# A change to a kernel

A Trainium2 kernel in raw Bass. Each change is traced through the code before it is run; then its result is given, and at the end why.

## The inputs

From the reference program:

~~~python
D_MODEL = 1024
BATCH = 1
SEQ = 512
DEPTH = 2
GRID_W = 64
CTX_LEN = 256
EPS = 1e-6
POOL_WINDOWS = (2, 4, 8, 16)
POOL_GROUPS = len(POOL_WINDOWS)
POOL_GROUP_DIM = D_MODEL // 8
POOL_WIDTH = POOL_GROUPS * POOL_GROUP_DIM
SGU_HEADS = 4
SGU_HEAD_DIM = D_MODEL // 8
SGU_WIDTH = SGU_HEADS * SGU_HEAD_DIM
CHUNK = 128
AB_IN = 2 * POOL_WIDTH + 3 * SGU_WIDTH
AB_MIX = POOL_WIDTH + SGU_WIDTH
FNET_HEADS = 4
FNET_HEAD_DIM = D_MODEL // 8
FNET_WIDTH = FNET_HEADS * FNET_HEAD_DIM
MLA_HEADS = 8
QK_NOPE = 64
QK_ROPE = 32
V_DIM = 64
Q_LORA = D_MODEL // 4
KV_LORA = D_MODEL // 8
MLA_WIDTH = MLA_HEADS * V_DIM
CD_IN = 2 * FNET_WIDTH + Q_LORA + KV_LORA + QK_ROPE + MLA_WIDTH
CD_MIX = FNET_WIDTH + MLA_WIDTH
ROPE_AXIS = QK_ROPE // 2
ROPE_BASE = 10000.0
Q_BLOCK = 128
ALPHA = (2 * DEPTH) ** 0.25
BETA = (8 * DEPTH) ** -0.25
N_EVEN = (DEPTH + 1) // 2
N_ODD = DEPTH // 2
CHUNK_2 = 64
HEAD_DIM = 64
N_HEADS_TOTAL = D_MODEL // HEAD_DIM
N_HEADS_B = N_HEADS_TOTAL // 4
def setup_inputs(seed=0):
    out = dict(first_inputs(seed))
    for name, value in second_inputs(seed + 1).items():
        if name != "x":
            out[name + "_2"] = value
    return out
def setup_inputs(seed=0):
    import zlib
    import numpy as np
    out = dict(_drawn_inputs(seed))
    spreads = {}
    factors = {'ctx': 8.0,
     'c_ctx': 5.279,
     'ab_b_mod': 8.0,
     'ab_pool_scale': 8.0,
     'ab_sgu_b': 8.0,
     'cd_b_mod': 8.0,
     'cd_q_norm': 8.0,
     'cd_kv_norm': 8.0,
     'cd_w_q_up': 6.632,
     'diff_lambda_k1_2': 8.0,
     'rel_bias_2': 2.681}
    for name, (base, spread) in spreads.items():
        noise = np.random.default_rng([zlib.crc32(name.encode()), seed]).standard_normal(out[name].shape)
        drawn = base * np.exp(spread * noise) if base else spread * noise
        out[name] = __import__('jax').numpy.asarray(drawn.astype(out[name].dtype))
    for name, factor in factors.items():
        out[name] = (out[name] * factor).astype(out[name].dtype)
    return out
~~~

## The kernel

This version passes the check below. Parts that the changes do not touch are left out, as marked.

~~~python
from contextlib import ExitStack
import math
import numpy as np
import concourse.bass as bass
from concourse import mybir
F32 = mybir.dt.float32
F32R = mybir.dt.float32r
ACT = mybir.ActivationFunctionType
ALU = mybir.AluOpType
AX = mybir.AxisListType
P = 128
D = 1024
KT = D // P
L = 512
LC = 256
LA = L + LC
# ... lines 17 to 31 left out
CW = 256
# ... lines 33 to 59 left out
AB_FAST = (2, 3, 8, 9, 4, 5)
AB_ORDER = (((1, "A11", "a"), (6, "S2", "b"), (2, "A12", "a")), ((5, "S1", "c"), (7, "S3", "b"), (3, "S4", "c"), (4, "A22", "b")))
AB_HALF = 384
# ... lines 63 to 87 left out
    def mark(self, event):
        self.count += self.step
        self.values[event] = self.count
        return self.sem, self.step
# ... lines 92 to 102 left out
        self.slots, self.at = list(slots), 0
# ... lines 104 to 112 left out
def weight_plan():
# ... lines 114 to 121 left out
    for ch, columns in enumerate(CD_CHUNKS):
# ... lines 123 to 130 left out
    for layer in range(DEPTH):
        for f in (1, 2):
            if f == 2:
                for c, (_, pieces) in enumerate(MIX_CHUNKS):
# ... lines 135 to 143 left out
def mix_streams():
# ... lines 145 to 147 left out
    for letter, name, items in (("a", "band_scores", bands), ("b", "band_turn", bands), ("d", "diff_scores", diffs),
                                ("e", "diff_weights", diffs), ("f", "diff_turn", diffs)):
        streams[letter] = [(name, i, *item) for i, item in enumerate(items)]
# ... lines 151 to 194 left out
    at = {letter: iter([step for step in steps if engine in MIX_ENGINES[step[0]].split()]) for letter, steps in mix_streams().items()}
    order = [next(at[letter]) for letter in MIX_LETTERS[engine]]
    assert all(next(rest, None) is None for rest in at.values())
# ... lines 198 to 203 left out
def build(nc, A, out):
# ... lines 205 to 209 left out
    with ctx:
        signals = []
        def signal(name, step=1):
            signals.append(Signal(ctx.enter_context(nc.semaphore(name)), step))
            return signals[-1]
        cols_landed, ident_landed = signal("columns_landed", 16), signal("ident_landed", 16)
        x_landed, ctx_landed = [signal(f"x_landed_{i}", 16) for i in range(NT)], signal("ctx_landed", 16)
        ctx_part_landed = [signal(f"ctx_part_landed_{i}", 16) for i in range(4)]
        raw_landed = [signal(f"raw_landed_{i}", 16) for i in range(2)]
        mod_landed = [signal(f"mod_w_landed_{i}", 16) for i in range(8)]
        late_landed = [signal(f"late_mod_landed_{i}", 16) for i in range(3)]
        pool_w_landed, sgu_w_landed, sgu_b_landed = (signal(f"{n}_landed", 16) for n in ("pool_w", "sgu_w", "sgu_b"))
        pre_g_landed = signal("pre_g_landed", 16)
        count_landed, post_g_landed = signal("inv_count_landed", 16), signal("post_g_landed", 16)
        g_row_landed, b_row_landed = signal("g_row_landed", 16), signal("b_row_landed", 16)
        dft_d_landed, dft_l_landed, mla_landed = (signal(f"{n}_landed", 16) for n in ("dft_d", "dft_l", "mla"))
        band_landed, stick_landed = signal("band_bias_landed", 16), signal("stick_consts_landed", 16)
        lam_landed, dist_landed = signal("lambda_consts_landed", 16), signal("distances_landed", 16)
        stored = signal("stored", 16)
        psum_full = signal("psum_full")
        w_hi_made, silu_c_made, mod_row_made = signal("w_hi_made"), signal("silu_c_made"), signal("mod_row_made")
        scaled_act, h_hi_made, ab_kept = signal("scaled_by_act"), signal("h_hi_made"), signal("ab_kept")
# ... lines 232 to 242 left out
        scale_made, part_made, h_lo_made = signal("one_plus_scale_made"), signal("scaled_by_dve"), signal("h_lo_made")
# ... lines 244 to 249 left out
        fast_rounded, fast_first = signal("fast_tokens_rounded"), signal("fast_first_mixed")
        fast_summed, fast_kept, fast_mixed, fast_t = signal("fast_summed"), signal("fast_product_kept"), signal("fast_weights_mixed"), signal("fast_tokens_mixed")
# ... lines 252 to 254 left out
        consts_set, zeroed, pooled = signal("consts_set"), signal("pool_in_zeroed"), signal("pooled")
# ... lines 256 to 291 left out
        ab_stage = sb(stage_scope, "ab_stage", [P, 4 * AB_HALF])
# ... lines 293 to 326 left out
        ctx_scope, ab = ExitStack(), ExitStack()
# ... lines 328 to 339 left out
        inv_cnt = sb(ab, "inv_count", [P, LA])
        pool_w = sb(ab, "pool_w", [P, 4, P])
        u_gated = sb(ab, "u_gated", [P, 4, LA])
        v_norm = sb(ab, "v_norm", [P, 6, BANK])
        t2_scope = ExitStack()
        t2_room = sb(t2_scope, "t2_hi", [P, 4 * AB_HALF], F32R)
# ... lines 346 to 351 stand in the diff
        ab_tail = ExitStack()
        ab_spare = [(sb(ab_tail, "spare_hi", [P, 2048], F32R), sb(ab_tail, "spare_lo", [P, 2048], F32R)) for _ in range(2)]
        ab_g, ab_b = sb(ab_tail, "g_row", [P, D]), sb(ab_tail, "b_row", [P, D])
        ab_tail.close()
# ... lines 356 to 458 left out
        def by_k(room, at, nk=4):
            return room[:, at * AB_HALF:(at + nk) * AB_HALF].rearrange("p (k n) -> p k n", k=nk)
        x_plain = x_first[:, :, :].rearrange("p a b -> p (a b)")
        ab_t_hi = {5: by_k(t_room, 0), 7: by_k(rows_room, 0), 6: by_k(t2_room, 0)}
        ab_t_lo = {5: [by_k(t_room, 4)], 7: [by_k(rows_room, 4)], 6: [by_k(t_room, 8, 2), by_k(rows_room, 8, 2)]}
        ab_t_plain = {5: [by_k(x_plain, 4)], 7: [by_k(rows_plain, 4)], 6: [by_k(x_plain, 8, 2), by_k(rows_plain, 8, 2)]}
        def ab_block(k_half, half_):
            return [t[:, 4 * k_half:4 * k_half + 4, half_ * AB_HALF:(half_ + 1) * AB_HALF] for t in ab_tokens]
# ... lines 467 to 472 left out
        def ab_parts(name):
            slot, n, nk = {"A1": (0, 0, 8), "A11": (0, 0, 4), "A12": (0, 4, 4), "S1": (0, 8, 4), "S2": (0, 12, 4), "S12": (0, 8, 8),
# ... lines 475 to 513 left out
        def weights(key):
            nk, n = shape_of(CHUNK[key])
# ... lines 516 to 537 left out
        def rows_of(hd):
            return slice(32 * ROPE_AT[hd % 4], 32 * ROPE_AT[hd % 4] + 32)
# ... lines 540 to 545 left out
        work_order = [("xs", 0, 0), ("xs", 0, 1), ("xc", 0), ("xs", 1, 0), ("xs", 1, 1), ("xs", 2, 0), ("xs", 2, 1), ("xc", 1), ("xs", 3, 0), ("xs", 3, 1), ("xc", 2), ("xc", 3)]
# ... lines 547 to 553 left out
        work_number = {event: i for i, event in enumerate(work_order)}
        def work_tile(event):
            return work[work_number[event] % 3]
        def work_free(event):
# ... lines 558 to 561 left out
            if was[0] == "stage":
                return fast_summed["ab", len(AB_FAST) - 1, "end"]
# ... lines 564 to 569 left out
            return h_lo_made[was]
# ... lines 571 to 575 left out
        def sync_program(sp):
            loaded = [0]
            def raws_to(end):
                while loaded[0] < min(end + 1, len(PLAN)):
                    c = loaded[0]
                    name, layer, kind, c0, n, _ = PLAN[c]
                    nk, width = shape_of(c)
                    if kind == "rows":
                        src = A[name][layer][c0:c0 + 2 * P, :]
                    elif kind == "latents":
                        src = A[name][layer][c0:c0 + L, LATENTS:LATENTS + LATENT_N]
                    elif kind == "pieces":
                        src = A[name][layer][:, c0[-1][0]:c0[-1][0] + c0[-1][1]]
                    elif name == "ab_w_in":
                        src = None
                    else:
                        src = A[name][layer][:, c0:c0 + n]
                    dst = raw[c % 2][:, 0:nk * width].rearrange("p (k n) -> p k n", k=nk)
                    if c > 1:
                        before = key_of[c - 2]
                        if before[0] == "mod":
                            sp.wait_ge(*psum_full["modp", before[1]])
                        else:
                            sp.wait_ge(*w_lo_made[before])
                    if kind == "pieces" and len(c0) == 2:
                        first_piece = A[name][layer][:, c0[0][0]:c0[0][0] + P]
                        sp.dma_start(dst[:, :, 0:P], first_piece.rearrange("(k p) n -> p k n", p=P)).then_inc(*raw_landed[c % 2].mark(("first", c)))
                        dst = dst[:, :, P:CW]
                    src = A["l_ab_w_in"][c0 // CW].rearrange("p (k n) -> p k n", k=KT) if src is None else src.rearrange("(k p) n -> p k n", p=P)
                    sp.dma_start(dst, src).then_inc(*raw_landed[c % 2].mark(c))
                    loaded[0] += 1
# ... lines 607 to 610 left out
            for p in range(4):
# ... lines 612 to 614 left out
                if p == 0:
                    raws_to(1)
                for c in ((0,), (), (1,), (2, 3))[p]:
                    at = slice(2 * c * LC, (2 * c + 2) * LC)
# ... lines 619 to 625 left out
            def late(m):
                s = m % 3 if m < 12 else 0
                before = 8 + m - (1 if m > 12 else 3)
                sp.wait_ge(*psum_full["modp", before + (before < 20 and not before % 2) if m > 2 else 7])
# ... lines 630 to 637 stand in the diff
            sp.dma_start(pool_w[:, :, :], A["ab_pool_w"][0].rearrange("g c d -> c g d")).then_inc(*pool_w_landed.mark("all"))
            late(3)
            late(4)
            raws_to(4)
            late(5)
            late(6)
            late(7)
# ... lines 645 to 662 stand in the diff
            sp.dma_start(sgu_b[:, :, :], A["ab_sgu_b"][0].partition_broadcast(P)).then_inc(*sgu_b_landed.mark("all"))
            raws_to(CHUNK["ab_out", 0] + 2)
            plain_tokens()
            raws_to(CHUNK["ab_out", 0] + 3)
            sp.wait_ge(*h_lo_made["sgu", 3, 1])
            sp.dma_start(ab_g[:, :], A["ab_ln_g"][0].partition_broadcast(P)).then_inc(*g_row_landed.mark("ab"))
            sp.dma_start(ab_b[:, :], A["ab_ln_b"][0].partition_broadcast(P)).then_inc(*b_row_landed.mark("ab"))
            raws_to(CHUNK["cd_in", 0] + 5)
# ... lines 671 to 676 left out
            for i in range(4):
                if i == 2:
                    raws_to(CHUNK["cd_in", 0] + 6)
# ... lines 680 to 685 left out
            raws_to(CHUNK["cd_in", 0] + 6)
# ... lines 687 to 690 left out
            raws_to(CHUNK["cd", 0] + 5)
            sp.wait_ge(*h_lo_made["attn", NT - 1])
            sp.dma_start(cd_g[:, :], A["cd_ln_g"][0].partition_broadcast(P)).then_inc(*g_row_landed.mark("cd"))
            sp.dma_start(cd_b[:, :], A["cd_ln_b"][0].partition_broadcast(P)).then_inc(*b_row_landed.mark("cd"))
            sp.dma_start(pre_g[:, :], A["ffn1_pre_g_2"][0].partition_broadcast(P)).then_inc(*pre_g_landed.mark("cd"))
            def gains(s, layer):
                g = A["mix_post_g_2"] if s[0] == "mix" else A[f"ffn{s[1]}_post_g_2"]
                sp.dma_start(post_g[:, :], g[layer].partition_broadcast(P)).then_inc(*post_g_landed.mark(s))
                if s[0] == "mix":
                    sp.wait_ge(*psum_full["bv", s, 4 * NT - 1])
                if s != ("ffn", 2, DEPTH - 1):
# ... lines 702 to 704 left out
                    sp.dma_start(pre_g[:, :], after.partition_broadcast(P)).then_inc(*pre_g_landed.mark(s))
            before = None
            for layer in range(DEPTH):
                for s in (("ffn", 1, layer), ("mix", layer), ("ffn", 2, layer)):
                    begin = CHUNK["mix_in", layer, 0] if s[0] == "mix" else CHUNK["gate", s[1], layer, 0]
                    if s[0] == "ffn":
                        raws_to(begin + 4)
                        sp.wait_ge(*residual["scaled", before or "cd", NT - 1])
                        gains(s, layer)
                    if s[0] == "mix":
                        raws_to(begin + 3)
                        sp.wait_ge(*psum_full["y", before, NT - 1])
                        sp.dma_start(band_bias[:, :, :], A["l_band_bias"][layer].rearrange("h q k -> q h k")).then_inc(*band_landed.mark(layer))
                        sp.dma_start(far[:, :], A["l_far_bias"][layer].partition_broadcast(P)).then_inc(*band_landed.mark(layer))
# ... lines 719 to 721 left out
                        raws_to(begin + 4)
                        sp.dma_start(sub_g[:, :], A["diff_subln_g_2"][layer].partition_broadcast(P)).then_inc(*lam_landed.mark(layer))
                        for i, name in enumerate(("q1", "k1", "q2", "k2")):
                            sp.dma_start(lam[:, i, :], A[f"diff_lambda_{name}_2"][layer].partition_broadcast(P)).then_inc(*lam_landed.mark(layer))
                        raws_to(CHUNK[s, 3])
                        sp.wait_ge(*weighed["sum", s, 4 * NT - 1])
                        gains(s, layer)
                    before = s
            raws_to(len(PLAN))
# ... lines 731 to 737 left out
        def tensor_program(pe):
# ... lines 739 to 862 left out
            def values_part(p):
# ... lines 864 to 866 left out
                for k in (2 * p, 2 * p + 1):
                    pe.wait_ge(*h_lo_made["xs", p, k % 2])
# ... lines 869 to 874 left out
            def ctx_values_part(p):
                w = weights(("ab_in", 6))
                pe.wait_ge(*h_lo_made["xc", p])
# ... lines 878 to 957 left out
            def fast_products(q, part):
                key, banks = fast_ab[q], fast_banks.setdefault(q, {})
                for product, name, to in AB_ORDER[part]:
# ... lines 961 to 976 left out
                    if q == 0 and product > 3:
                        pe.wait_ge(*fast_t["ab", "lo", product])
# ... lines 979 to 1025 left out
            def ab_ready(k):
                pe.wait_ge(*h_lo_made[("pool", k, 0) if k < 4 else ("sgu", k - 4, 0)])
# ... lines 1028 to 1487 left out
        def scalar_program(act):
# ... lines 1489 to 1499 left out
            def split_hi(key):
                c = CHUNK[key]
                nk, n = shape_of(c)
# ... lines 1503 to 1658 left out
            def tokens_rounded():
                act.wait_ge(*fast_t["ab", "mixed"])
                for product in (6, 5, 7):
                    for i, plain in enumerate(ab_t_plain[product]):
                        nk = 4 // len(ab_t_plain[product])
# ... lines 1664 to 1674 left out
            def first_sums(q):
                key = fast_ab[q]
                act.wait_ge(*fast_first[key])
                hi, _, plain = ab_parts("S12")
# ... lines 1679 to 1682 left out
            def fast_first_half(q):
# ... lines 1684 to 1689 left out
                hi, _, plain = ab_parts("S34")
# ... lines 1691 to 1876 left out
            def ffn(f, layer, before, more):
# ... lines 1878 to 1888 left out
                def hi_blocks(key, name):
                    if name == "A1":
                        act.wait_ge(*raw_landed[CHUNK[key] % 2][CHUNK[key]])
                        act.wait_ge(*psum_full["used", slot_before[key]])
                        dst = w_split[slot_of[key]][0][:, 0:2 * L].rearrange("p (k n) -> p k n", k=KT)
                        src = raw[CHUNK[key] % 2][:, :].rearrange("p (k n) -> p k n", k=KT)[:, :, 0:P]
                    else:
                        dst, src = fast_weights(key, "A22")[0], fast_block(key, 1, 1)
                    act.activation(dst, src, ACT.Copy).then_inc(*w_hi_made.mark((key, name)))
                def hi_mixed(key, name):
                    act.wait_ge(*(fast_first if name in ("S1", "S2") else fast_mixed)[key, name])
                    dst, _, src = fast_weights(key, name)
                    act.activation(dst, src, ACT.Copy).then_inc(*w_hi_made.mark((key, name)))
# ... lines 1902 to 1915 left out
                act.wait_ge(*fast_t["mixed", s])
                for i in range(4):
                    act.activation(t_hi[:, i, :, :], t_plain[:, i, :, :], ACT.Copy).then_inc(*fast_rounded.mark((s, i)))
# ... lines 1919 to 1958 left out
            def mixing(layer, before):
                s = ("mix", layer)
                def put(c0, half_, off, n):
                    dst, scale = feature[c0]
# ... lines 1963 to 2068 left out
        def vector_program(dve):
            def split_lo(key):
                c = CHUNK[key]
                nk, n = shape_of(c)
                hi, lo = split_tiles(key)
                dve.wait_ge(*w_hi_made[key])
                dve.tensor_tensor(lo[:, 0:nk * n], raw[c % 2][:, 0:nk * n], hi[:, 0:nk * n].bitcast(F32),
                                  ALU.subtract).then_inc(*w_lo_made.mark(key))
# ... lines 2077 to 2079 left out
            def split_first(key, rest):
# ... lines 2081 to 2083 left out
                dve.tensor_tensor(lo[:, at], raw[c % 2][:, at], hi[:, at].bitcast(F32),
                                  ALU.subtract).then_inc(*w_lo_made.mark(key if rest else (key, "first")))
            def split_columns(key, j):
# ... lines 2087 to 2089 left out
                dve.tensor_tensor(lo, whole, hi.bitcast(F32), ALU.subtract).then_inc(*w_lo_made.mark(key if j else (key, "first")))
            def split_piece(c, i):
# ... lines 2092 to 2095 left out
                dve.tensor_tensor(lo[:, at], raw[CHUNK[key] % 2][:, at], hi[:, at].bitcast(F32),
                                  ALU.subtract).then_inc(*w_lo_made.mark(key if i == 3 else (key, i)))
            def split_lo_of(event, o, src, hi):
                dve.wait_ge(*h_hi_made[event])
                dve.tensor_tensor(o, src, hi.bitcast(F32), ALU.subtract).then_inc(*h_lo_made.mark(event))
# ... lines 2101 to 2103 left out
            def mod_turn(n):
                dst, name, ch = mods(n)
# ... lines 2106 to 2112 left out
                m.then_inc(*mod_made.mark(("sum", n)))
                freed[event] = mod_made["sum", n]
                dve.wait_ge(*mod_made["sum", n])
                dve.tensor_tensor(out_, out_, col(name, 2 * ch, 2).unsqueeze(2).broadcast_to([P, 2, 2]), ALU.add).then_inc(*mod_made.mark(n))
            def late_turns(numbers):
                dst, name, ch = mods(numbers[0])
# ... lines 2119 to 2123 left out
                m.then_inc(*mod_made.mark(("sum", numbers[-1])))
                freed[event] = mod_made["sum", numbers[-1]]
                dve.wait_ge(*mod_made["sum", numbers[-1]])
                dve.tensor_tensor(dst[:, at, :], dst[:, at, :], col(name, 2 * ch, n).unsqueeze(2).broadcast_to([P, n, 2]), ALU.add).then_inc(
                    *mod_made.mark(numbers[-1]))
            def turn(kind, t, hi, lo, off, scale, shift):
# ... lines 2130 to 2136 left out
                m.then_inc(*part_made.mark(("sum", event)))
                freed[event] = part_made["sum", event]
                dve.wait_ge(*part_made["sum", event])
# ... lines 2140 to 2143 left out
            def layer_norm(s, t, tile, grow, g_row):
# ... lines 2145 to 2171 left out
                if s == "cd":
# ... lines 2173 to 2175 left out
                    dve.scalar_tensor_tensor(out=tile, in0=tile, scalar=stat("ln", i, 12, 13), in1=g_row[:, :], op0=ALU.subtract,
# ... lines 2177 to 2195 left out
            def turn_lo(s, t):
                for h in range(2):
                    event = ("rt", s, t, h)
                    ks, at = slice(4 * h, 4 * h + 4), slice(t * P, (t + 1) * P)
                    split_lo_of(event, main_lo[:, ks, at], full(event).rearrange("p (k n) -> p k n", k=4), main_hi[:, ks, at])
                    freed[event] = h_lo_made[event]
            def last_add(t):
                dve.wait_ge(*residual["x", LAST, t - 1])
                for h in range(2):
                    sl = slice(h * BANK, (h + 1) * BANK)
# ... lines 2206 to 2209 left out
                for h in range(2):
                    sl = slice(h * BANK, (h + 1) * BANK)
                    dve.scalar_tensor_tensor(out=X[:, t, sl], in0=wide[0][:, sl], scalar=stat("rms", t, 2, 3), in1=X[:, t, sl], op0=ALU.mult,
                                             op1=ALU.add).then_inc(*residual.mark(("x", LAST, t, h)))
            def residual_add(s, t):
# ... lines 2215 to 2218 left out
                if t == 0:
                    dve.wait_ge(*post_g_landed[s])
# ... lines 2221 to 2227 left out
            def down(s, nk, sink, more=True, split_ff=None):
                first_chunk, chunks = CHUNK[s, 0], nk // 2
# ... lines 2230 to 2254 left out
            def features(p):
# ... lines 2256 to 2258 left out
                dve.tensor_scalar(scale1[:, 2 * p:2 * p + 2, :], mod_ab[:, 8 + 2 * p:10 + 2 * p, :], 1.0, None, ALU.add).then_inc(*scale_made.mark(("ab", p)))
                event, k = ("xs", p, 1), 2 * p + 1
# ... lines 2261 to 2264 left out
                dve.tensor_scalar(w[:, :], x_turned[:, k, :], scale1[:, k, 0:1], mod_ab[:, k, 0:1], ALU.mult, ALU.add).then_inc(*part_made.mark(("sum", event)))
                if p == 0:
                    split_first(("ab_in", 6), False)
                dve.wait_ge(*part_made["sum", event])
                for j in range(2):
                    split_lo_of(("xs", p, j), ab_lo[0][:, 2 * p + j, :], work_tile(("xs", p, j))[:, :], ab_hi[0][:, 2 * p + j, :])
# ... lines 2271 to 2273 left out
                    split_first(("ab_in", 0), True)
                for c in ((0,), (), (1,), (2, 3))[p]:
                    event, ks = ("xc", c), slice(2 * c, 2 * c + 2)
# ... lines 2277 to 2282 stand in the diff
                dve.wait_ge(*psum_full["v", 7, t])
                for i, ps in zip(heads, places):
                    m = dve.bn_stats(stat("v", i, 0, 6), ps)
                m.then_inc(*v_stats.mark((t, 0)))
                dve.wait_ge(*v_stats[t, 0])
                for i in heads:
                    m = dve.bn_aggr(stat("v", i, 6, 8), stat("v", i, 0, 6))
# ... lines 2290 to 2295 stand in the diff
                m.then_inc(*v_normed.mark(t))
                freed["v", 6, t] = freed["v", 7, t] = v_normed[t]
# ... lines 2298 to 2310 stand in the diff
                dve.tensor_tensor(t1, t1, b11, ALU.subtract)
                for i in range(2):
                    at = slice(2 * i, 2 * i + 2)
                    dve.tensor_tensor(t2[i], t3[:, at, :], b11[:, at, :], ALU.add).then_inc(*fast_t.mark(("ab", "T2", i)))
                for i in range(2):
                    at = slice(2 * i, 2 * i + 2)
                    dve.wait_ge(*fast_t["ab", "T2", i])
                    m = dve.tensor_tensor(b21[:, at, :], b21[:, at, :], t2[i], ALU.subtract)
                m.then_inc(*fast_t.mark(("ab", "mixed")))
            def tokens_rest():
                for product in (6, 5, 7):
                    dve.wait_ge(*fast_rounded["ab", product])
                    nk = 4 // len(ab_t_lo[product])
                    for i, (lo, plain) in enumerate(zip(ab_t_lo[product], ab_t_plain[product])):
                        hi = ab_t_hi[product][:, nk * i:nk * i + nk, :]
                        m = dve.tensor_tensor(lo, plain, hi.bitcast(F32), ALU.subtract)
                    m.then_inc(*fast_t.mark(("ab", "lo", product)))
            def last_rest():
                hi, lo = ab_block(0, 1)
                dve.wait_ge(*fast_rounded["ab", 4])
                dve.tensor_tensor(lo, by_k(ab_stage, 0), hi.bitcast(F32), ALU.subtract).then_inc(*fast_t.mark(("ab", "lo", 4)))
            def first_parts(q):
                key = fast_ab[q]
                s1, s2 = (ab_parts(name)[2] for name in ("S1", "S2"))
# ... lines 2335 to 2338 left out
                dve.tensor_tensor(s2, s1, fast_block(key, 0, 0), ALU.subtract).then_inc(*fast_first.mark(key))
# ... lines 2340 to 2342 left out
                dve.tensor_tensor(lo, src, hi.bitcast(F32), ALU.subtract).then_inc(*w_lo_made.mark((key, "A1")))
            def first_rests(q):
                key = fast_ab[q]
                hi, lo, plain = ab_parts("S12")
                dve.wait_ge(*w_hi_made[key, "S12"])
                dve.tensor_tensor(lo, plain, hi.bitcast(F32), ALU.subtract).then_inc(*w_lo_made.mark((key, "S12")))
            def last_parts(q):
# ... lines 2350 to 2352 left out
                dve.tensor_tensor(s4, fast_block(key, 1, 0), fast_block(key, 1, 1), ALU.subtract)
                dve.tensor_tensor(s3, fast_block(key, 0, 0), fast_block(key, 0, 1), ALU.subtract).then_inc(*fast_mixed.mark((key, "S3")))
# ... lines 2355 to 2358 left out
                dve.tensor_tensor(lo, fast_block(key, 1, 1), hi.bitcast(F32), ALU.subtract).then_inc(*w_lo_made.mark((key, "A22")))
                hi, lo, plain = ab_parts("S34")
                dve.wait_ge(*w_hi_made[key, "S34"])
                dve.tensor_tensor(lo, plain, hi.bitcast(F32), ALU.subtract).then_inc(*w_lo_made.mark(key))
            def half_sums(q):
                dve.wait_ge(*fast_kept["ab", q, "5"])
                for name in ("6", "5"):
# ... lines 2366 to 2371 stand in the diff
                dve.wait_ge(*psum_full["fast", "ab", q, 3])
                dve.tensor_tensor(ab_places(q)[0], ab_stages("6"), full(event, AB_HALF), ALU.add).then_inc(*fast_summed.mark(("ab", q, "12")))
                freed[event] = fast_summed["ab", q, "12"]
            def last_block(q):
                times = AB_FAST[q] in (4, 5)
# ... lines 2377 to 2381 left out
                if times:
                    rest = ab_target(q)[:, AB_HALF:]
                    dve.wait_ge(*silu_made["fast", "ab", AB_FAST.index(AB_FAST[q] + 4), "rest"])
                    dve.wait_ge(*fast_summed["ab", q, "21"])
                    dve.tensor_tensor(rest, rest, ab_stage[:, AB_HALF:], ALU.mult).then_inc(*fast_summed.mark(("ab", q, "end")))
            def first_block(q):
                event, at = ("fast", "ab", q, "a"), slice(0, AB_HALF)
                dve.wait_ge(*silu_made["fast", "ab", AB_FAST.index(AB_FAST[q] + 4), "first"])
                dve.wait_ge(*psum_full["fast", "ab", q, 2])
                dve.tensor_tensor(ab_target(q)[:, at], ab_target(q)[:, at], full(event, AB_HALF), ALU.mult).then_inc(*fast_summed.mark(("ab", q, "11")))
                freed[event] = fast_summed["ab", q, "11"]
            def fast_first_half(q):
# ... lines 2394 to 2396 left out
                if AB_FAST[q] in (4, 5):
                    first_block(q)
            def fast_second_half(q):
                half_sums(q)
                if q + 1 < len(AB_FAST):
                    first_parts(q + 1)
                middle_blocks(q)
                if q + 1 < len(AB_FAST):
# ... lines 2405 to 2408 left out
            for step in AB_STEPS:
# ... lines 2410 to 2413 left out
                    split_at(CHUNK["ab_in", step[1]])
                elif kind == "turned":
                    late_turns(step[1:])
                elif kind == "mix":
                    mix_tokens()
                elif kind == "rounded":
                    tokens_rest()
                elif kind == "last_rounded":
                    last_rest()
                elif kind == "first_parts":
                    first_parts(0)
                    first_rests(0)
                elif kind == "fast":
                    (fast_second_half if step[2] else fast_first_half)(step[1])
            def mid_product(event):
                kind, g, r = event
                off, n = RANGES[r]
                w = work_tile(event)[:, 0:n]
                dve.wait_ge(*work_free(event))
                dve.wait_ge(*psum_full[event])
                if kind == "pool":
                    dve.scalar_tensor_tensor(out=w, in0=full(event, n), scalar=col("ab_pool_scale", g), in1=silu_ga[:, g, off:off + n],
                                             op0=ALU.mult, op1=ALU.mult).then_inc(*part_made.mark(event))
                    freed[event] = part_made[event]
                    return
                dve.tensor_tensor(w.rearrange("p (q i) -> p q i", i=P), full(event, n).rearrange("p (q i) -> p q i", i=P),
                                  sgu_b[:, g, :].unsqueeze(1).broadcast_to([P, n // P, P]), ALU.add).then_inc(*part_made.mark(("biased", event)))
                freed[event] = part_made["biased", event]
                dve.wait_ge(*part_made["biased", event])
                dve.tensor_tensor(w, w, u_gated[:, g, off:off + n], ALU.mult).then_inc(*part_made.mark(event))
# ... lines 2444 to 2448 left out
            for n, event in enumerate(AB_MID):
                if event == ("sgu", 0, 0):
                    split_at(CHUNK["ab_out", 1])
                    dve.wait_ge(*fast_summed["ab", len(AB_FAST) - 1, "end"])
# ... lines 2453 to 2509 left out
            def fold_tokens(hd):
                near, away = f_in[:, hd, 0:2 * P], f_in[:, hd, 2 * P:]
                dve.wait_ge(*cd_kept["cd", hd // 2, hd % 2])
                dve.tensor_tensor(f_fh[:, hd, :], near, away, ALU.subtract)
# ... lines 2514 to 2516 left out
                dve.tensor_tensor(away[:, P:], near[:, 0:P], near[:, P:], ALU.subtract).then_inc(*f_folded.mark(hd))
# ... lines 2518 to 2593 left out
            def fnet_gate(g):
# ... lines 2595 to 2597 left out
                dve.tensor_tensor(work_tile(event)[:, :], full(event), silu_fg[:, g, :], ALU.mult).then_inc(*part_made.mark(event))
# ... lines 2599 to 2638 left out
            for t in range(NT):
# ... lines 2640 to 2643 left out
                dve.tensor_tensor(wv, full(event).rearrange("p (k n) -> p k n", k=4), silu_dg[:, :, t * P:(t + 1) * P],
                                  ALU.mult).then_inc(*part_made.mark(event))
# ... lines 2646 to 2660 left out
            def ffn(f, layer, before, more):
# ... lines 2662 to 2671 left out
                def mix_tokens():
                    def block(k_half, half_):
                        return [t[:, 4 * k_half:4 * k_half + 4, half_ * quarter:(half_ + 1) * quarter].bitcast(F32) for t in (main_hi, main_lo)]
                    t1, t2, t3, t4 = [t_plain[:, i, :, :] for i in range(4)]
                    b11, b21 = [wide[i][:, :].rearrange("p (k n) -> p k n", k=4) for i in range(2)]
                    dve.wait_ge(*h_lo_made["rt", before, NT - 1, 1])
                    for dst, b in ((t1, block(0, 1)), (b11, block(0, 0)), (t3, block(1, 1)), (b21, block(1, 0))):
                        m = dve.tensor_tensor(dst, b[0], b[1], ALU.add)
                    m.then_inc(*fast_t.mark(("plain", s)))
                    dve.wait_ge(*fast_t["plain", s])
                    dve.tensor_tensor(t3, t3, t1, ALU.subtract).then_inc(*fast_t.mark(("T3", s)))
                    dve.wait_ge(*fast_t["T3", s])
                    dve.tensor_tensor(t1, t1, b11, ALU.subtract)
                    split_at(CHUNK["gate", f, layer, 1])
                    dve.tensor_tensor(t2, t3, b11, ALU.add).then_inc(*fast_t.mark(("T2", s)))
                    dve.wait_ge(*fast_t["T2", s])
                    dve.tensor_tensor(t4, b21, t2, ALU.subtract).then_inc(*fast_t.mark(("mixed", s)))
                def lo_blocks(key, name):
                    dve.wait_ge(*w_hi_made[key, name])
                    if name == "A1":
                        dst, hi = [w_split[slot_of[key]][j][:, 0:2 * L].rearrange("p (k n) -> p k n", k=KT) for j in (1, 0)]
                        src = raw[CHUNK[key] % 2][:, :].rearrange("p (k n) -> p k n", k=KT)[:, :, 0:P]
                    else:
                        hi, dst, _ = fast_weights(key, "A22")
                        src = fast_block(key, 1, 1)
                    dve.tensor_tensor(dst, src, hi.bitcast(F32), ALU.subtract).then_inc(*w_lo_made.mark((key, name)))
                def lo_mixed(key, name):
# ... lines 2699 to 2701 left out
                    hi, lo, plain = fast_weights(key, name)
                    dve.tensor_tensor(lo, plain, hi.bitcast(F32), ALU.subtract).then_inc(*w_lo_made.mark(key if name == "S4" else (key, name)))
                def first_mixed(key):
# ... lines 2705 to 2709 left out
                    dve.tensor_tensor(s2, s1, fast_block(key, 0, 0), ALU.subtract).then_inc(*fast_first.mark((key, "S2")))
                def last_mixed(key):
                    s2, s3, s4 = (fast_weights(key, name)[2] for name in ("S2", "S3", "S4"))
                    dve.tensor_tensor(s3, fast_block(key, 0, 0), fast_block(key, 0, 1), ALU.subtract).then_inc(*fast_mixed.mark((key, "S3")))
                    dve.wait_ge(*fast_first[key, "S2"])
                    dve.tensor_tensor(s4, fast_block(key, 1, 0), s2, ALU.subtract).then_inc(*fast_mixed.mark((key, "S4")))
# ... lines 2716 to 2752 left out
                def ff_rest(c):
                    dve.wait_ge(*ff_hi_made["ff", s, c])
                    at = slice(2 * c, 2 * c + 2)
                    dve.tensor_tensor(ff_lo[:, at, :], ff_plain[:, at, :], ff_hi[:, at, :].bitcast(F32), ALU.subtract).then_inc(*ff_lo_made.mark(("ff", s, c)))
# ... lines 2757 to 2760 left out
                for i in range(4):
                    dve.wait_ge(*fast_rounded[s, i])
                    m = dve.tensor_tensor(t_lo[:, i, :, :], t_plain[:, i, :, :], t_hi[:, i, :, :].bitcast(F32), ALU.subtract)
                m.then_inc(*fast_t.mark(("lo", s)))
# ... lines 2765 to 2795 left out
            def mixing(layer, before):
# ... lines 2797 to 2805 left out
                def minus_lambda():
                    dve.wait_ge(*lam_exp[s])
                    dve.tensor_tensor(lam_s[:, 4:5], lam_s[:, 2:3], lam_s[:, 3:4], ALU.subtract).then_inc(*lam_made.mark(("difference", s)))
# ... lines 2809 to 2811 left out
                for step in MIX_ORDER["dve"]:
# ... lines 2813 to 2854 left out
                    elif kind == "diff_scores":
                        _, i, h, t = step
                        width = (t + 1) * P
                        for mp in range(2):
# ... lines 2859 to 2864 left out
                            if mp == 1 and i > 1:
                                dve.wait_ge(*weighed["sum", s, i - 2])
# ... lines 2867 to 2870 left out
                    elif kind == "diff_weights":
# ... lines 2872 to 2882 left out
                        dve.scalar_tensor_tensor(out=w0, in0=w1, scalar=stat("diff", i, 6, 7), in1=w0, op0=ALU.mult,
                                                 op1=ALU.add).then_inc(*weighed.mark(("sum", s, i)))
# ... lines 2885 to 2914 left out
                    elif kind == "stick_cut":
# ... lines 2916 to 2918 left out
                        dve.tensor_tensor(z[:, :], z[:, :], soft[:, :], ALU.subtract).then_inc(*stick_dve.mark(("cut", s, h)))
# ... lines 2920 to 2934 left out
                    elif kind == "assemble_turn":
                        _, t, part = step
                        k0, k1 = ((0, 3), (3, 5))[part]
                        event, n, at = ("ot", s, t, part), k1 - k0, slice(t * P, (t + 1) * P)
                        split_lo_of(event, main_lo[:, k0:k1, at], full(event, n * P).rearrange("p (k n) -> p k n", k=n), main_hi[:, k0:k1, at])
                        freed[event] = h_lo_made[event]
# ... lines 2941 to 2963 left out
        def gpsimd_program(pool):
# ... lines 2965 to 2969 left out
            pool.wait_ge(*consts_set["half"])
            pool.wait_ge(*psum_full["modp", 7])
            pool.memset(pooled_in[:, :, :], 0.0).then_inc(*zeroed.mark("all"))
            for t in (step[1] for step in AB_STEPS if step[0] == "vn"):
                rsqrt(("v", t), v_stat(t, 8), v_stat(t, 7), 4)
            for g, window in enumerate(POOL_WINDOWS):
                pool.wait_ge(*count_landed[g])
                pool.wait_ge(*ab_kept["ab", 1, 1, 1])
                if g:
                    pool.wait_ge(*pooled[g - 1])
                src, width, span, side = pooled_in[:, g, :], LA + 3 * HALO, 1, 0
                while span < window:
                    width -= span
                    dst = sums[:, side, :]
                    pool.tensor_tensor(dst[:, 0:width], src[:, 0:width], src[:, span:span + width], ALU.add).then_inc(*pooled.mark(("sum", g, span)))
                    pool.wait_ge(*pooled["sum", g, span])
# ... lines 2986 to 2992 stand in the diff
                i = {"ab_x": 0, "ab_c": 4, "cd": 6}[s] + t
                rsqrt(("ln", s, t), stat("ln", i, 14, 15), stat("ln", i, 13, 14), 1)
            for step, s, t in AB_TAIL:
# ... lines 2996 to 3123 left out
    A = {n: nc.dram_tensor(f"in_{n}", a.shape, mybir.dt.from_np(a.dtype), kind="ExternalInput").ap()
         for n, a in arrays.items()}
# ... lines 3126 to 3129 left out
~~~

## The check

Each version is built for the chip and then run in the instruction-level simulator with its race detector on. The run must end, and the outputs must be finite and agree with the reference within bounds. A version can fail by a data race, a semaphore race, a deadlock, NaN or inf, wrong values, a read of memory that it has not written, or a refusal by the build. The simulator fills memory that was never written with NaN and refuses most reads of bytes that still belong to an earlier tile.

## Change 1, to the kernel above

~~~diff
--- before.py
+++ after.py
@@ -346,6 +346,7 @@
         t2_scope.close()
         sgu_wT = sb(ab, "sgu_wT", [P, 4, P])
         sgu_b = sb(ab, "sgu_b", [P, 4, P])
+        counts_of = [u_gated[:, 3, :] if g % 2 else inv_cnt[:, :] for g in range(4)]
         late_w = [t[:, 0:3, :].rearrange("p a b -> p (a b)")[:, 0:KT * CW].rearrange("p (k n) -> p k n", n=CW) for t in (u_gated, silu_ga)]
         late_w.append(late_sums[:, :, :])
         ab.close()
@@ -630,8 +631,8 @@
                 w, c0 = LATE_MOD[m]
                 sp.dma_start(late_w[s], mod_chunk(w, c0)).then_inc(*late_landed[s].mark(m))
             def inv_count(g):
-                sp.wait_ge(*(pooled[g - 1] if g else psum_full["modp", 8 + 11]))
-                sp.dma_start(inv_cnt[:, :], A["k_inv_count"][g].partition_broadcast(P)).then_inc(*count_landed.mark(g))
+                sp.wait_ge(*(pooled[g - 2] if g > 1 else psum_full["modp", 7 if g else 8 + 11]))
+                sp.dma_start(counts_of[g], A["k_inv_count"][g].partition_broadcast(P)).then_inc(*count_landed.mark(g))
             raws_to(3)
             for m in range(3):
                 late(m)
@@ -645,18 +646,17 @@
             raws_to(5)
             for m in range(8, 12):
                 late(m)
+            inv_count(1)
             inv_count(0)
             late(12)
             raws_to(6)
-            for m in range(13, 15):
-                late(m)
+            late(13)
+            inv_count(2)
+            late(14)
+            inv_count(3)
             raws_to(7)
             late(15)
-            inv_count(1)
-            raws_to(8)
-            inv_count(2)
             raws_to(9)
-            inv_count(3)
             raws_to(CHUNK["ab_out", 0])
             sp.wait_ge(*psum_full["fast", "ab", len(AB_FAST) - 1, 6])
             sp.dma_start(sgu_wT[:, :, :], A["l_sgu_turned"]).then_inc(*sgu_w_landed.mark("all"))
@@ -2277,6 +2277,16 @@
                     split_lo_of(event, ab_lo[1][:, ks, :], work_tile(event)[:, :].rearrange("p (k n) -> p k n", k=2), ab_hi[1][:, ks, :])
             for p in range(4):
                 features(p)
+            def plain_half(n):
+                dst, (hi, lo) = ((ab_t_plain[5][0], ab_block(0, 1)), (by_k(x_plain, 0), ab_block(0, 0)), (ab_t_plain[7][0], ab_block(1, 1)),
+                                 (by_k(ab_stage, 0), ab_block(1, 0)))[n // 2]
+                at = slice(2 * (n % 2), 2 * (n % 2) + 2)
+                if n == 0:
+                    dve.wait_ge(*scaled_act["xs", 3, 0])
+                    dve.wait_ge(*scaled_act["xc", 3])
+                    dve.wait_ge(*part_made["sum", ("xs", 3, 1)])
+                    dve.wait_ge(*h_lo_made["xc", 3])
+                dve.tensor_tensor(dst[:, at, :], hi[:, at, :].bitcast(F32), lo[:, at, :].bitcast(F32), ALU.add).then_inc(*fast_t.mark(("ab", "plain")))
             def v_norms(t):
                 heads = [4 * t + hd for hd in range(4)]
                 places = [full(("v", 6 + hd // 2, t), P, hd % 2 * P + v_place(6 + hd // 2, t)) for hd in range(4)]
@@ -2290,6 +2300,7 @@
                 m.then_inc(*v_stats.mark((t, 1)))
                 dve.wait_ge(*v_stats[t, 1])
                 bias_variance(("v", t), v_stat(t, 7), 1.0)
+                plain_half(t)
                 dve.wait_ge(*rsqrt_made["v", t])
                 for hd, i, ps in zip(range(4), heads, places):
                     m = dve.tensor_scalar(v_norm[:, t, hd * P:(hd + 1) * P], ps, stat("v", i, 6, 7), stat("v", i, 8, 9), ALU.subtract, ALU.mult)
@@ -2298,13 +2309,8 @@
             def mix_tokens():
                 (t1,), (t3,), t2 = ab_t_plain[5], ab_t_plain[7], ab_t_plain[6]
                 b11, b21 = by_k(x_plain, 0), by_k(ab_stage, 0)
-                dve.wait_ge(*scaled_act["xs", 3, 0])
-                dve.wait_ge(*scaled_act["xc", 3])
-                dve.wait_ge(*part_made["sum", ("xs", 3, 1)])
-                dve.wait_ge(*h_lo_made["xc", 3])
-                for dst, b in ((t1, ab_block(0, 1)), (b11, ab_block(0, 0)), (t3, ab_block(1, 1)), (b21, ab_block(1, 0))):
-                    m = dve.tensor_tensor(dst, b[0].bitcast(F32), b[1].bitcast(F32), ALU.add)
-                m.then_inc(*fast_t.mark(("ab", "plain")))
+                plain_half(6)
+                plain_half(7)
                 dve.wait_ge(*fast_t["ab", "plain"])
                 dve.tensor_tensor(t3, t3, t1, ALU.subtract).then_inc(*fast_t.mark(("ab", "T3")))
                 dve.wait_ge(*fast_t["ab", "T3"])
@@ -2366,6 +2372,8 @@
                     dve.tensor_tensor(ab_stages(name), ab_stages(name), ab_stages("1"), ALU.add).then_inc(*fast_summed.mark(("ab", q, "half", name)))
             def middle_blocks(q):
                 dve.wait_ge(*fast_summed["ab", q, "half", "5"])
+                if AB_FAST[q] == 9:
+                    dve.wait_ge(*pooled[3])
                 dve.wait_ge(*fast_kept["ab", q, "67"])
                 dve.tensor_tensor(ab_places(q)[2], ab_stages("5"), ab_stages("67"), ALU.add).then_inc(*fast_summed.mark(("ab", q, "22")))
                 event = ("fast", "ab", q, "c")
@@ -2986,7 +2994,7 @@
                     src, side, span = dst, 1 - side, 2 * span
                 for r, (off, n) in enumerate(RANGES):
                     o, a = PAD_OFF[r] - window // 2, pooled_in[:, g, PAD_OFF[r]:PAD_OFF[r] + n]
-                    pool.tensor_tensor(src[:, o:o + n], src[:, o:o + n], inv_cnt[:, off:off + n], ALU.mult).then_inc(*pooled.mark(("mean", g, r)))
+                    pool.tensor_tensor(src[:, o:o + n], src[:, o:o + n], counts_of[g][:, off:off + n], ALU.mult).then_inc(*pooled.mark(("mean", g, r)))
                     pool.wait_ge(*pooled["mean", g, r])
                     pool.tensor_tensor(a, src[:, o:o + n], a, ALU.subtract).then_inc(*pooled.mark(g))
             def ln_deviation(s, t):
~~~

### Trace

1. The diff, hunk by hunk.
- `counts_of` is new: groups 0 and 2 use `inv_cnt`, groups 1 and 3 use `u_gated[:, 3, :]`, 768 fp32 per partition.
- `inv_count(g)` waits on `pooled[g - 2]` for g > 1, on `modp` 7 for g = 1 and on `modp` 19 for g = 0. It writes `counts_of[g]` and still marks `count_landed`.
- The SP order becomes count 1, count 0, `late(12)`, `raws_to(6)`, `late(13)`, count 2, `late(14)`, count 3, `raws_to(7)`, `late(15)`, `raws_to(9)`.
- `plain_half(n)` is new on DVE, for n = 0..7, writing halves of `x_plain`, `rows_plain` and `ab_stage`.
- `v_norms(t)` calls `plain_half(t)` after `bias_variance`.
- `mix_tokens` loses its waits and four adds, and calls halves 6 and 7.
- `middle_blocks` waits on `pooled[3]` when the product is 9.
- The Pool multiply reads `counts_of[g]`.

2. Bounds and legality. `u_gated` is `[P, 4, LA]`, so row 3 is a legal `[P, 768]` view, and `[:, off:off + n]` stays within it like `inv_cnt`. `late_w[0]` takes rows 0:3 flattened and cuts them to 8 * 256 = 2048 of 2304 words, so late weights never touch row 3. The Pool operands are all in SBUF. No allocation is added.

3. Is row 3 of `u_gated` free when count 1 is loaded? Count 1 waits on `modp` 7, the gate that `late(0)` also uses for rows 0..2, and it is issued after `raws_to(5)` and `late(11)`. The next writer should be the gate product 9, in `AB_FAST` at q = 3. By the slices in `first_block` and `last_block`, block 11 takes columns 0:384 of the target and the rest lies above. If the target covers heads 2 and 3, head 3 holds blocks 21 and 22. `ab_places` and `ab_target` are left out. `middle_blocks` now waits on `pooled[3]` before writing its place 2, which precedes `last_block`. The printed lines show no earlier write to row 3.

4. Can the new `pooled[3]` wait close a cycle? It needs Pool to finish four groups, hence SP to issue counts 2 and 3. Count 2 waits on `pooled[0]`, which needs `ab_kept["ab", 1, 1, 1]`, the norms' rsqrt and count 0. Count 3 waits on `pooled[1]`, which needs count 1, already issued. Between them `late(14)` has before = 8 + 14 - 1 = 21 and waits on `modp` 21, the product of m = 13, whose load was issued just before count 2. SP then resumes with `raws_to(7)`. Pool does not wait for DVE's fast products in the printed lines. The PE order of late products is left out; nothing printed closes a cycle.

5. `plain_half`. For t = 0..5 the index n // 2 is 0,0,1,1,2,2 and the slices are 0:2 and 2:4, so t1, b11 and t3 are filled; n = 6, 7 fill b21 in `ab_stage`. All eight halves are covered once. The four removed waits return at n == 0; `v_norms(0)` must run first, and the order in `AB_STEPS` is left out. `h_lo_made["xc", 3]` is the last such mark of `features`, so its value covers the earlier ones. Every half marks the same event, so the stored value is the last one, and `mix_tokens` waits for the eighth increment. All those increments come from DVE. Destinations are [P, 2, 384], as are the sources. Is `rows_plain` free as early as `v_norms(4)`? Its other users are left out, so no fault can be claimed.

6. Now `count_landed` itself: one semaphore with step 16. In mark order the values are count 1 -> 16, count 0 -> 32, count 2 -> 48, count 3 -> 64. Pool's waits come in group order: 32, 16, 48, 64. Counts 1 and 0 may be in flight together. Pool's first wait is for 32, the sum of both full increments, so it means both have landed. Its wait for 16 afterwards is already met and guards data proved landed. The first pair is safe.

7. The second pair: can count 3 be in flight while count 2 has not landed? Previously `inv_count(g)` waited on `pooled[g - 1]`, which Pool reaches only after waiting for `count_landed[g - 1]`, so one count load was in flight at a time. Now count 3 waits on `pooled[1]`. That event follows counts 0 and 1 and says nothing about count 2. `late(14)` in between waits on `modp` 21, which depends on loads issued before count 2, not on count 2. So SP can issue count 3 while count 2 is moving.

8. What does Pool's wait at g = 2 then prove? `pool.wait_ge(*count_landed[g])` waits for 48, from a base of 32. Count 2 can supply up to 16, and so can count 3, which needs no action by Pool after `pooled[1]`. Page "DMA: Bandwidth & Descriptors" of the Trainium skill says a DMA posts its sixteen increments piecewise as its engines finish, that two DMAs in flight on one semaphore can fill a wait early, and that each in-flight slot should have its own semaphore. Some of count 3's increments can therefore complete the 48. Pool would then multiply by `inv_cnt` while count 2 is still writing it.

9. Does issue on the same SP queue save it? The same page says completion is not FIFO per issuing engine and that a shared queue is no substitute for the completion semaphore. The full 64 would be unambiguous, but Pool reads `counts_of[2]` after 48. The next `pool.wait_ge(*pooled[g - 1])` covers Pool's own work only. No printed line orders count 2's landing before count 3's issue.

10. A point against: `raw_landed[c % 2].mark(("first", c))` is followed at once by a second DMA on the same semaphore. Whether anything waits on that first value is in omitted lines, so it does not show how the detector treats such a pair. Elsewhere `x_landed`, `ctx_part_landed`, `mod_landed` and `late_landed` are split into one signal per load or slot.

11. Weighing. Slot reuse is ordered: count 2 overwrites `inv_cnt` after `pooled[0]`, and count 3 overwrites row 3 after `pooled[1]`. The token sums are complete. The hidden early use of `rows_plain` is an open risk without evidence. The demonstrated fault is the wait for 48, which increments of count 2 and count 3 can both meet. It is expected to appear as a semaphore race, ahead of any wrong value. The main doubt is how the detector ranks two loads on one queue.

Verdict before the run: it fails with a semaphore race (chance of passing: 33 in 100).

### Result

The version failed with a semaphore race.

~~~text
SemaphoreRace: SP (I-120) increments semaphore 128:inv_count_landed from 48 to 64 and is not ordered after Pool (I-28602)'s wait for it >= 48, which can be met by SP (I-116) (incremented it to 48) and also by this update: on hardware the wait may pass after either.
~~~

## Trying a fix

Steps 7 to 9 found this: SP I-120 is count 3 (48 to 64), SP I-116 count 2 (to 48), and Pool I-28602 the g = 2 wait. A repair must separate both overlapping pairs; one semaphore per buffer does so and keeps the early loads.

~~~diff
--- before.py
+++ after.py
@@ -221,5 +221,5 @@
         pool_w_landed, sgu_w_landed, sgu_b_landed = (signal(f"{n}_landed", 16) for n in ("pool_w", "sgu_w", "sgu_b"))
         pre_g_landed = signal("pre_g_landed", 16)
-        count_landed, post_g_landed = signal("inv_count_landed", 16), signal("post_g_landed", 16)
+        count_landed, post_g_landed = [signal(f"inv_count_landed_{i}", 16) for i in range(2)], signal("post_g_landed", 16)
         g_row_landed, b_row_landed = signal("g_row_landed", 16), signal("b_row_landed", 16)
         dft_d_landed, dft_l_landed, mla_landed = (signal(f"{n}_landed", 16) for n in ("dft_d", "dft_l", "mla"))
@@ -633,5 +633,5 @@
             def inv_count(g):
                 sp.wait_ge(*(pooled[g - 2] if g > 1 else psum_full["modp", 7 if g else 8 + 11]))
-                sp.dma_start(counts_of[g], A["k_inv_count"][g].partition_broadcast(P)).then_inc(*count_landed.mark(g))
+                sp.dma_start(counts_of[g], A["k_inv_count"][g].partition_broadcast(P)).then_inc(*count_landed[g % 2].mark(g))
             raws_to(3)
             for m in range(3):
@@ -2982,5 +2982,5 @@
                 rsqrt(("v", t), v_stat(t, 8), v_stat(t, 7), 4)
             for g, window in enumerate(POOL_WINDOWS):
-                pool.wait_ge(*count_landed[g])
+                pool.wait_ge(*count_landed[g % 2][g])
                 pool.wait_ge(*ab_kept["ab", 1, 1, 1])
                 if g:
~~~

Each semaphore counts 16, then 32. Count 2 is issued after `pooled[0]` and count 3 after `pooled[1]`, both behind Pool's wait for the earlier load of that buffer, so no wait can be met by the wrong load. One more semaphore is needed. The remaining risks are a left-out use of `count_landed` and early writes to `rows_plain` or row 3 of `u_gated`, which the race may have hidden; a pass is likelier than not. Chance of passing: 79 in 100.

The patched version passed the check.

The pass confirms that the reported race is gone and that nothing behind it fails the check; the patched version was not run on a chip. The patch cures the fault, costs one semaphore and gives up no overlap. Only counts 2 and 3 put data at risk, since Pool's wait for 32 already proves that counts 0 and 1 landed. The wait for 16 that follows is already met and guards data proved landed. So the runs do not show that a repair "must separate both overlapping pairs".

## Why change 1 failed

A wait on a shared semaphore proves one load only if no other load's uncounted increments can fill it. Before change 1, load g waited on `pooled[g - 1]`, which Pool reaches only after its own wait for load g - 1, so one count load was in flight at a time.

The DMA page of the Trainium skill states the rule. On a chip Pool could multiply by a partly loaded `inv_cnt`; not run.

The trace in hindsight. The forecast was right, and steps 7 to 9 decided it. The marks 16, 32, 48, 64, Pool's waits 32, 16, 48, 64 and 8 * 256 = 2048 of 2304 hold on a recount. Step 6's "safe" holds for the data, since the wait for 32 comes first; the message names only the second pair. The doubt of steps 10 and 11 is settled for these loads: the detector objects although both are issued by SP. Steps 3, 4 and 5 leaned on left-out lines (`ab_places`, the PE order, `AB_STEPS`, users of `rows_plain`); the patched version keeps those parts of the change and passes, so the check found no fault there.

To carry over. When a change lets loads overlap that used to run one at a time, check for each wait on their shared completion semaphore that every increment it does not count is ordered after the wait or after the increments it counts. Otherwise give each slot its own semaphore, or wait for the sum of all the loads in flight.
